# A change to a kernel

A Trainium2 kernel in raw Bass for eight cores. Each change is traced through the code before it is run; then its result is given, and at the end why.

## The inputs

From the reference program:

~~~python
D_MODEL = 1024
BATCH = 16
SEQ = 2048
DEPTH = 1
GLA_HEADS = 4
GLA_DK = D_MODEL // 2
GLA_DV = D_MODEL
GLA_HK = GLA_DK // GLA_HEADS
GLA_HV = GLA_DV // GLA_HEADS
GLA_RANK = 16
GLA_TAU = 16.0
GLA_CHUNK = 64
LOG_DECAY_FLOOR = -1.25
GMLP_WIDTH = D_MODEL
GMLP_GROUPS = 8
GMLP_GC = GMLP_WIDTH // GMLP_GROUPS
GMLP_CHUNK = 128
EPS = 1e-6
IN_SPLITS = (GLA_DK, GLA_DK, GLA_DV, GLA_DV, GLA_RANK, GLA_RANK,
             GMLP_WIDTH, GMLP_WIDTH, GMLP_WIDTH, D_MODEL, D_MODEL)
IN_WIDTH = sum(IN_SPLITS)
def setup_inputs(seed: int = 0) -> dict:
    key = jax.random.key(seed)
    ks = jax.random.split(key, 20)
    D = D_MODEL
    nrm = lambda k, shape, s: jax.random.normal(k, shape, dtype=jnp.float32) * s
    return {
        'x': nrm(ks[0], (BATCH, SEQ, D), 1.0),
        'c': nrm(ks[1], (BATCH, D), 1.0),
        'norm_g': 1.0 + nrm(ks[2], (DEPTH, D), 0.02),
        'w_ada': nrm(ks[3], (DEPTH, D, 3 * D), 0.5 * D ** -0.5),
        'b_ada': nrm(ks[4], (DEPTH, 3 * D), 0.02),
        'w_in': nrm(ks[5], (DEPTH, D, IN_WIDTH), D ** -0.5),
        'alpha_fw_w': nrm(ks[6], (DEPTH, GLA_RANK, GLA_DK), GLA_RANK ** -0.5),
        'alpha_fw_b': nrm(ks[7], (DEPTH, GLA_DK), 0.1),
        'alpha_bw_w': nrm(ks[8], (DEPTH, GLA_RANK, GLA_DK), GLA_RANK ** -0.5),
        'alpha_bw_b': nrm(ks[9], (DEPTH, GLA_DK), 0.1),
        'gla_norm_g': 1.0 + nrm(ks[10], (DEPTH, GLA_HEADS, GLA_HV), 0.02),
        'gmlp_ln_g': 1.0 + nrm(ks[11], (DEPTH, GMLP_WIDTH), 0.02),
        'gmlp_ln_b': nrm(ks[12], (DEPTH, GMLP_WIDTH), 0.02),
        'gmlp_ws': nrm(ks[13], (DEPTH, GMLP_GROUPS, GMLP_CHUNK, GMLP_CHUNK), GMLP_CHUNK ** -0.5),
        'gmlp_bs': 1.0 + nrm(ks[14], (DEPTH, GMLP_GROUPS, GMLP_CHUNK), 0.02),
        'w_br_gla': nrm(ks[15], (DEPTH, GLA_DV, D), GLA_DV ** -0.5),
        'w_br_gmlp': nrm(ks[16], (DEPTH, GMLP_WIDTH, D), GMLP_WIDTH ** -0.5),
        'w_out': nrm(ks[17], (DEPTH, D, D), D ** -0.5),
        'final_g': 1.0 + nrm(ks[18], (D,), 0.02),
    }
~~~

## The kernel

This version passes the check below. Parts that the changes do not touch are left out, as marked.

~~~python
from contextlib import ExitStack
import math
import numpy as np
import concourse.bass as bass
import concourse.mybir as mybir
from concourse.bass_utils import run_bass_kernel_spmd
F32 = mybir.dt.float32
BF16 = mybir.dt.bfloat16
I32 = mybir.dt.int32
AF = mybir.ActivationFunctionType
ALU = mybir.AluOpType
NCORES = 8
D = 1024
SEQ = 2048
NSEQ = 2
ST = 256
NST = NSEQ * SEQ // ST
PER = SEQ // ST
# ... lines 19 to 21 left out
C_Q, C_K, C_V, C_ZG, C_RAF, C_RAB, C_U, C_VS, C_ZM, C_MGLA, C_MGMLP = (
    0, 512, 1024, 2048, 3072, 3088, 3104, 4128, 5152, 6176, 7200)
H = (slice(0, 512), slice(512, 1024))
# ... lines 25 to 28 left out
def build_program():
    nc = bass.Bass("TRN2", target_bir_lowering=False)
    def din(name, shape, dt=F32):
        return nc.dram_tensor(name, list(shape), dt, kind="ExternalInput").ap()
# ... lines 33 to 44 left out
    w_brg = din("w_br_gla", [D, D])
    w_brm = din("w_br_gmlp", [D, D])
    w_out = din("w_out", [D, D])
# ... lines 48 to 53 left out
    out = nc.dram_tensor("out", [NSEQ * SEQ, D], F32, kind="ExternalOutput").ap()
    hts = nc.dram_tensor("s_hts", [NST, 128, 8 * ST], BF16, kind="Internal").ap()
    vsc = nc.dram_tensor("s_v", [NST, 128, 2 * D], BF16, kind="Internal").ap()
# ... lines 57 to 63 stand in the diff
    with ExitStack() as top:
        def sem(name):
            return top.enter_context(nc.semaphore(name))
        def sems(prefix, names):
            return [sem(prefix + n) for n in names.split()]
        def sb(stack, name, shape, dtype, n=None):
            if n is None:
                return stack.enter_context(nc.sbuf_tensor(name, list(shape), dtype))
            return [stack.enter_context(nc.sbuf_tensor("%s_%d" % (name, i), list(shape), dtype)) for i in range(n)]
        def flat(t):
            return t[:].rearrange("p a b -> p (a b)")
        P = [top.enter_context(nc.psum_tensor("ps%d" % i, [128, 1024], F32)) for i in range(4)]
        PB = [p[:, :].bitcast(BF16) for p in P]
        class Own:
            def __init__(self, s):
                self.sem, self.n = s, 0
            def mark(self, ins):
                ins.then_inc(self.sem, 1)
                self.n += 1
        own_a, own_d, own_p = Own(sem("act_own")), Own(sem("dve_own")), Own(sem("pool_own"))
        Wvs, Wu, Wv, Wzm, Wqk, Wst = [sb(top, "W%d" % i, [128, 8, 1024], BF16) for i in range(6)]
# ... lines 85 to 87 left out
        gngT = sb(top, "gngT", [128, 8], F32)
# ... lines 89 to 91 left out
        BB = sb(top, "BB", [128, 8, 128], F32)
        lngT = sb(top, "lngT", [128, 8], F32)
        G1T = sb(top, "G1T", [128, 8, NSEQ], F32)
# ... lines 95 to 104 stand in the diff
        def st1(q):
            return q // PER, (q // PER) * PER + PER - 1 - q % PER
        def xrows(g, k):
            return x[g * ST + k * 128:g * ST + (k + 1) * 128, :]
        xn = sb(top, "xn", [128, 2, D], BF16)
        ss = sb(top, "ss", [128, 2], F32, 2)
        hT = sb(top, "hT", [128, 8, ST], BF16, 2)
        RA4 = sb(top, "RA4", [98, ST], BF16)
        L = [sb(top, "L" + dn, [128, 16, 65], F32) for dn in "fb"]
        C = [sb(top, "C" + dn, [128, 16, 65], F32) for dn in "fb"]
# ... lines 115 to 118 left out
        T = sb(top, "T", [128, D], F32)
        Sb = sb(top, "Sb", [128, D], BF16, 2)
        G = sb(top, "G", [128, D], F32, 2)
        st = sb(top, "st", [128, 2, 12], F32)
        mv = sb(top, "mv", [128, 2, 2], F32)
        vsn = sb(top, "vsn", [128, 2, D], BF16)
        gu = sb(top, "gu", [128, 2, D], F32)
        prodT = sb(top, "prodT", [128, 2, D], BF16)
# ... lines 127 to 133 stand in the diff
        lnbT = sb(top, "lnbT", [128, 8], F32)
        lorow = sb(top, "lorow", [98, 1], F32)
        i2 = sb(top, "i2", [2, 2], F32)
        wa = [flat(w).bitcast(F32)[:, k * 2 * D:(k + 1) * 2 * D] for w in (Wst, Wqk) for k in range(2)]
        mod = flat(gu)[0:2, :]
        bada2 = flat(qk).bitcast(F32)[0:2, :]
        A4 = [flat(prodT).bitcast(F32)[0:98, dn * 512:(dn + 1) * 512] for dn in range(2)]
        ws32 = T[:].rearrange("p (a b) -> p a b", a=8)
        msk32 = flat(ktok).bitcast(F32)
        ones32 = Sb[0][:].bitcast(F32)[:, 0:128]
        (p_ra, p_vs, p_kt, p_zf, p_zb, p_kv, p_u, p_v, p_zm, p_h, p_sg, p_q, p_k, p_gt) = sems(
            "p_", "ra vs kt zf zb kv u v zm h sg q k gt")
        (a_ss, a_vs, a_kt, a_ex, a_ln, a_s, a_u, a_lr, a_E, a_eg, a_zm, a_v) = sems(
# ... lines 147 to 172 stand in the diff
        sz = [flat(BB), flat(C[1])[:, 0:D]]
        og = [flat(wsT), mask65[:, 0:D]]
# ... lines 175 to 188 stand in the diff
        def q_of(g):
            return g // PER * PER + PER - 1 - g % PER
        def load_h(e, s):
# ... lines 192 to 198 left out
            e.dma_start(out=flat(hT[s % 2]), in_=hts[s]).then_inc(ld_h[s % 2], 16)
        def load_pr(e, s):
            e.wait_ge(st_pr, 16 * (q_of(s) + 1))
# ... lines 202 to 205 left out
            e.dma_start(out=flat(prodT2[s % 2]), in_=prs[s]).then_inc(ld_pr[s % 2], 16)
        def load_qk(e, s):
            e.wait_ge(st_qk, 16 * (q_of(s) + 1))
# ... lines 209 to 215 stand in the diff
            e.wait_ge(st_v[q % 2], 16 * (q // 2 + 1))
            if s >= 1:
                e.wait_ge(r_o, 2 * s)
# ... lines 219 to 222 left out
            e.dma_start(out=flat(vb2), in_=vsc[s]).then_inc(ld_v, 16)
        def load_sb(e, s):
# ... lines 225 to 228 left out
            for k in range(2):
                if (2 * s + k) % (2 * PER) != 2 * PER - 1:
# ... lines 231 to 233 left out
        def sp_setup(e):
            e.dma_start(out=scT[:], in_=cT[:, :, :]).then_inc(ld_sc, 16)
            for kc in range(8):
                if kc >= 4:
                    e.wait_ge(wa_mm, kc - 3)
# ... lines 239 to 245 stand in the diff
                    for dn in range(2):
                        e.dma_start(out=A4[dn], in_=A4_d[dn][:, :]).then_inc(ld_a4, 16)
                    e.dma_start(out=lorow[:], in_=lo_d[:, :]).then_inc(ld_a4, 16)
            e.dma_start(out=ws32, in_=wsT_d[:, :, :]).then_inc(b_in, 16)
            e.dma_start(out=flat(BB), in_=bs_d[0:1, :].broadcast_to([128, D])).then_inc(b_in, 16)
            e.dma_start(out=lnbT[:], in_=lnbT_d[:, :]).then_inc(b_in, 16)
            e.dma_start(out=lngT[:], in_=lngT_d[:, :]).then_inc(b_in, 16)
            e.dma_start(out=gngT[:], in_=gngT_d[:, :]).then_inc(b_in, 16)
            e.dma_start(out=msk32, in_=mskb_d[:, :]).then_inc(m_msk, 16)
        def sp_phase1(e):
# ... lines 256 to 262 stand in the diff
                e.dma_start(out=sbs[2 * st1(q)[1] + 1 - k], in_=Sb[(n - 1) % 2][:]).then_inc(st_sb[(n - 1) % 2], 16)
            def gate_load(kc):
                e.dma_start(out=stage[:, kc % 3, :], in_=w_ada[kc * 128:(kc + 1) * 128, 2 * D:3 * D]
                            ).then_inc(ld_ga[kc % 3], 16)
# ... lines 267 to 272 stand in the diff
            x_load(1)
            ht_store(0)
            for s in range(NST + 1):
                q = s - 1
                if q >= 0:
                    g = st1(q)[1]
                    if q % PER:
                        sb_store(q, 0)
                    e.wait_ge(d_kf, q + 1)
                    e.dma_start(out=qks[g], in_=flat(qk)).then_inc(st_qk, 16)
                if s + 2 < NST:
                    e.wait_ge(d_xn, s + 2)
                    x_load(s + 2)
                if s == NST - 1:
# ... lines 287 to 292 stand in the diff
                    e.wait_ge(p_u, 2 * NST)
                    w_load(Wu, W_MM, W_MM)
                if s == GATE_S - 1:
                    for kc in range(3):
                        gate_load(kc)
                    e.dma_start(out=grow, in_=b_ada[0:1, 2 * D:3 * D].broadcast_to([2, D])).then_inc(ld_bg, 16)
                if s == GATE_S:
                    for kc in range(3, 8):
                        e.wait_ge(p_gt, kc - 2)
                        gate_load(kc)
                    e.wait_ge(d_gt, 1)
# ... lines 304 to 313 stand in the diff
                    w_load(Wzm, W_BG, W_BG)
                    load_v(e, 0)
                    load_sb(e, 0)
                if s < NST:
                    g = st1(s)[1]
                    e.wait_ge(a_v, 2 * s + 2)
                    e.dma_start(out=vsc[g], in_=flat(vb[s % 2])).then_inc(st_v[s % 2], 16)
                if s == NST - 1:
                    e.wait_ge(p_v, 2 * NST)
                    w_load(Wv, W_BM, W_BM)
                if s < NST:
# ... lines 325 to 337 stand in the diff
                    if s + 1 < NST:
                        load_h(e, s + 1)
                        load_pr(e, s + 1)
                    for k in range(2):
# ... lines 342 to 362 stand in the diff
        def pool_setup(e):
            e.dma_start(out=ident[:], in_=ident_d[:, :]).then_inc(ld_id, 16)
            e.dma_start(out=mask65[:], in_=scan_d[0:1, :].broadcast_to([128, 1040])).then_inc(ld_id, 16)
            for blk in range(3):
                e.dma_start(out=Wra[:, :, 32 * blk:32 * blk + 32],
                            in_=w_in_v[:, :, C_RAF:C_RAF + 32]).then_inc(ld_wra, 16)
            e.memset(RA4[96:98, :], -1.0).then_inc(g_init, 1)
            e.wait_ge(g_init, 1)
            for dn in range(2):
                e.memset(flat(L[dn]), 0.0).then_inc(g_init, 1)
            e.memset(ones32, 1.0).then_inc(g_init, 1)
            e.memset(zero[:], 0.0).then_inc(g_init, 1)
            e.wait_ge(wa_ld[2], 32)
            for w, c0, s in ((Wvs, C_VS, ld_wvs), (Wu, C_U, ld_wu), (Wv, C_V, ld_wv), (Wzm, C_ZM, ld_wzm),
# ... lines 377 to 420 stand in the diff
                e.wait_ge(wa_ld[kc % 4], 16 * (kc // 4 + 1))
                for n in range(4):
                    ins = e.matmul(P[n // 2][0:2, H[n % 2]], lhsT=scT[:, kc, :], rhs=wa[kc % 4][:, n * 512:(n + 1) * 512],
                                   start=(kc == 0), stop=(kc == 7), skip_group_check=True)
                ins.then_inc(wa_mm, 1)
        def pe_mod(e):
            e.wait_ge(ld_c, 48)
            e.wait_ge(m_row, 2)
# ... lines 429 to 431 left out
            ins.then_inc(m_t, 1)
        def pe_rowsum(e):
            e.wait_ge(b_in, 80)
            e.wait_ge(g_init, 4)
            e.wait_ge(m_tr, 2)
# ... lines 437 to 439 left out
            ins.then_inc(b_rs, 1)
# ... lines 441 to 453 left out
        def pe_phase1(e):
# ... lines 455 to 489 left out
            for s in range(NST):
# ... lines 491 to 557 left out
                if s < NST:
# ... lines 559 to 561 left out
                    if s == 0:
                        e.wait_ge(b_wsb, 1)
                    sg(d, 0)
                    if s == 0:
                        e.wait_ge(ld_wqk, 16)
                    e.wait_ge(a_zm, 2 * s + 1)
                    fm(b, Wqk, h, 0).then_inc(p_q, 1)
                    if q >= 0 and has_kv(q, 1):
                        e.wait_ge(d_T, n_kv(q))
                    else:
                        e.wait_ge(a_v, 2 * s + 1)
# ... lines 573 to 578 stand in the diff
            def tm(pr, W, h, k):
                for n in range(2):
                    for kc in range(8):
                        ins = e.matmul(P[pr][:, H[n]], lhsT=h[:, kc, k * 128:(k + 1) * 128], rhs=W[:, kc, H[n]],
                                       start=(kc == 0), stop=(kc == 7))
                return ins
            def fm(pr, W, h, c0):
                for m in range(4):
                    for kc in range(8):
                        ins = e.matmul(P[pr][:, m * ST:(m + 1) * ST],
                                       lhsT=W[:, kc, c0 + m * 128:c0 + (m + 1) * 128], rhs=h[:, kc, :],
# ... lines 590 to 625 left out
            for s in range(NST + 1):
# ... lines 627 to 643 left out
                elif s < NST:
                    e.wait_ge(ld_qk, 16 * (s + 1))
                    e.wait_ge(v_bg, 2 * j + 1)
                    attn(a, 0)
                    e.wait_ge(v_bg, 2 * j + 2)
                    attn(c, 1)
                    e.wait_ge(v_bm, 2 * j + 1)
                    trans_kf()
                    e.wait_ge(ld_h[s % 2], 16 * (s // 2 + 1))
                    e.wait_ge(v_bm, 2 * j + 2)
                    tm(b, Wst, h, 0).then_inc(r_zg, 1)
                if s < NST:
# ... lines 656 to 658 left out
                    e.wait_ge(v_cp, 2 * s + 1)
                    e.wait_ge(ld_sb, 16 * (2 * (s + 1) - (s + 1) // PER))
                    gla_out(s, 0)
# ... lines 662 to 669 stand in the diff
                        e.wait_ge(v_bg, 2 * j + 2)
                    e.wait_ge(v_mrg, 2 * j + 2)
                    tm(c, Wqk, mrgT, 0).then_inc(r_wo, 1)
                if s < NST:
                    if has_kv(s, 1):
                        e.wait_ge(v_T, n_state(s, 0) + 1)
                        kv(s, 1)
                    e.wait_ge(v_cp, 2 * s + 2)
                    e.wait_ge(b_zg, 2 * s + 1)
                    gla_out(s, 1)
                if j >= 0:
                    if s < NST:
                        e.wait_ge(v_T, n_kv(s))
                    else:
                        e.wait_ge(v_bm, 2 * j + 1)
                    tm(d, Wqk, mrgT, 1).then_inc(r_wo, 1)
                if s < NST:
                    if j >= 0:
                        e.wait_ge(v_wo, 2 * j + 1)
                    tm(c, Wst, h, 1).then_inc(r_zg, 1)
                    if s == 0:
                        e.wait_ge(ld_w2[W_ML], 16)
                    e.wait_ge(v_og, 2 * s + 1)
# ... lines 693 to 715 left out
                    e.wait_ge(b_mm, 2 * s + 1)
                    fm(c, Wzm, ogT, 512).then_inc(r_bg, 1)
                    if s == 0:
                        e.wait_ge(ld_w2[W_BM], 16)
                    e.wait_ge(ld_pr[s % 2], 16 * (s // 2 + 1))
                    e.wait_ge(b_mm, 2 * s + 2)
                    fm(d, Wv, prodT2[s % 2], 0).then_inc(r_bm, 1)
                    fm(b, Wv, prodT2[s % 2], 512).then_inc(r_bm, 1)
        def act_setup(e):
            e.wait_ge(ld_sc, 16)
            e.activation(out=scT[:], in_=scT[:], func=AF.Silu).then_inc(sc_rdy, 1)
        def act_phase1(e):
            def state(q, k):
# ... lines 729 to 732 left out
                e.activation(out=Sb[(n - 1) % 2][:], in_=T[:], func=AF.Copy).then_inc(a_s, 1)
            def sumsq(q):
                if q >= 1:
# ... lines 736 to 742 stand in the diff
                e.wait_ge(own_a.sem, own_a.n)
                e.activation(out=ss[q % 2][:], in_=ss[q % 2][:], func=AF.Exp, scale=-0.5).then_inc(a_ss, 1)
            def gelu_vs(s, k):
                e.wait_ge(p_vs, 2 * s + k + 1)
                if s >= 1:
                    e.wait_ge(d_sg, 2 * (s - 1) + k + 1)
                e.activation(out=G[k][:], in_=P[b][:, :], func=AF.Gelu).then_inc(a_vs, 1)
            def gelu_u(s, n):
                e.wait_ge(p_u, 2 * s + n + 1)
                if s >= 1:
                    e.wait_ge(d_sg, 2 * (s - 1) + n + 1)
                e.activation(out=gu[:, n, :], in_=P[(d, a)[n]][:, :], func=AF.Gelu).then_inc(a_u, 1)
# ... lines 755 to 760 left out
            def decays(s, dn):
                lo, sg_ = dir_off[dn]
                e.wait_ge(d_sc, 2 * s + dn + 1)
                src = C[dn][:, :, lo:lo + 64]
# ... lines 765 to 771 left out
            for s in range(NST + 1):
# ... lines 773 to 806 left out
                if s < NST:
# ... lines 808 to 812 left out
                    own_a.mark(e.activation(out=mv[:, :, 1], in_=mv[:, :, 1], func=AF.Ln, bias=EPS))
                    e.wait_ge(own_a.sem, own_a.n)
                    e.activation(out=mv[:, :, 1], in_=mv[:, :, 1], func=AF.Exp, scale=-0.5).then_inc(a_lr, 1)
                    decays(s, 0)
                    decays(s, 1)
                    g = st1(s)[1]
                    e.activation(out=egf[:, g, :], in_=tot[0][:], func=AF.Exp)
                    e.activation(out=egb[:, g, :], in_=tot[1][:], func=AF.Exp).then_inc(a_eg, 1)
                    for n in range(2):
# ... lines 822 to 827 stand in the diff
                e.wait_ge(r_at, 2 * s + k + 1)
                if s >= 1:
# ... lines 830 to 833 left out
            def silu_zg(s, k):
                e.wait_ge(r_zg, 2 * s + k + 1)
                if s >= 1:
                    e.wait_ge(v_og, 2 * (s - 1) + k + 1)
                else:
                    e.wait_ge(d_sg, 2 * NST)
                    e.wait_ge(d_kb, NST)
                e.activation(out=sz[k][:], in_=P[(b, c)[k]][:, :], func=AF.Silu).then_inc(b_zg, 1)
            def state(s, k):
                n = n_state(s, k)
                e.wait_ge(v_Ts, n)
                if 2 * s + k >= 2:
                    e.wait_ge(r_o, 2 * s + k - 1)
                else:
                    e.wait_ge(st_sb[0], 16 * (PER * 2 - 1))
                    e.wait_ge(st_sb[1], 16 * (PER * 2 - 1))
# ... lines 850 to 852 left out
            def sumsq_o(s, k):
# ... lines 854 to 859 left out
                for h4 in range(4):
                    own_a.mark(e.activation(out=og[k][:, h4 * 256:(h4 + 1) * 256],
                                            in_=P[(a, b)[k]][:, h4 * 256:(h4 + 1) * 256], func=AF.Square,
                                            accum_out=sso[:, 4 * k + h4:4 * k + h4 + 1]))
            for s in range(NST + 1):
                j = s - 1
                if s < NST:
# ... lines 867 to 873 left out
                    e.activation(out=flat(ktok), in_=PB[d][:, 0:1024], func=AF.Copy).then_inc(b_kt, 1)
# ... lines 875 to 878 left out
                    e.wait_ge(own_a.sem, own_a.n)
                    own_a.mark(e.activation(out=sso[:], in_=sso[:], func=AF.Ln, scale=1.0 / 256, bias=EPS))
                    e.wait_ge(own_a.sem, own_a.n)
                    e.activation(out=sso[:], in_=sso[:], func=AF.Exp, scale=-0.5).then_inc(b_ro, 1)
                    if s + 1 < NST and (s + 1) % PER:
                        state(s + 1, 0)
                    silu_zg(s, 1)
# ... lines 886 to 896 stand in the diff
                        e.wait_ge(r_ml, 2 * s + n + 1)
                        if s >= 1:
                            e.wait_ge(v_mrg, 2 * (s - 1) + n + 1)
# ... lines 900 to 902 left out
                        e.activation(out=tl[n][:], in_=P[(a, d)[n]][:, :], func=AF.Tanh, scale=0.5).then_inc(b_ml, 1)
# ... lines 904 to 908 left out
                    e.activation(out=flat(ogT), in_=PB[b][:, :], func=AF.Copy).then_inc(b_ot, 1)
                    for n in range(2):
# ... lines 911 to 916 stand in the diff
                    own_a.mark(e.activation(out=ssx[:], in_=ssx[:], func=AF.Ln, scale=1.0 / D, bias=EPS))
                    e.wait_ge(own_a.sem, own_a.n)
                    e.activation(out=ssx[:], in_=ssx[:], func=AF.Exp, scale=-0.5).then_inc(b_rx, 1)
        def dve_setup(e):
            e.wait_ge(ld_a4, 48)
            for dn in range(2):
                own_d.mark(e.tensor_copy(out=alpha4[dn][0:98, :], in_=A4[dn]))
            e.wait_ge(own_d.sem, own_d.n)
            for dn in range(2):
                e.tensor_tensor(out=alpha4[dn][64:96, :], in0=A4[dn][64:96, :], in1=alpha4[dn][64:96, :],
                                op=ALU.subtract).then_inc(m_alpha, 1)
                e.scalar_tensor_tensor(out=alpha4[dn][96:98, :], in0=alpha4[dn][96:98, :],
                                       scalar=lorow[96:98, 0:1], in1=A4[dn][96:98, :], op0=ALU.mult,
                                       op1=ALU.subtract).then_inc(m_alpha, 1)
        def dve_mod(e):
            e.wait_ge(ld_c, 48)
            e.wait_ge(wa_mm, 8)
            for n in range(2):
                e.tensor_tensor(out=mod[:, n * 1024:(n + 1) * 1024], in0=P[n][0:2, :],
                                in1=bada2[:, n * 1024:(n + 1) * 1024], op=ALU.add).then_inc(m_row, 1)
            e.wait_ge(m_t, 1)
# ... lines 938 to 951 left out
        def dve_phase1(e):
# ... lines 953 to 969 left out
            def mults(s, kinds, pr):
                for kind, dn, ex, sm in kinds:
                    ins = e.tensor_tensor(out=qk[:, kind, :].rearrange("p (m t) -> p m t", t=64),
# ... lines 973 to 975 left out
            def decay(s, dn):
# ... lines 977 to 982 left out
                e.wait_ge(own_d.sem, own_d.n)
# ... lines 984 to 986 left out
                e.wait_ge(own_d.sem, own_d.n)
                lo = dir_off[dn][0]
                first = C[dn][:].rearrange("p (m two) t -> p m two t", two=2)[:, :, 0, lo:lo + 64]
                e.tensor_tensor(out=first, in0=first,
                                in1=tot[dn][:].rearrange("p (m two) -> p m two", two=2)[:, :, 0:1].broadcast_to(
                                    [128, 8, 64]), op=ALU.subtract).then_inc(d_sc, 1)
            def stats(s, k):
# ... lines 994 to 996 left out
                for n in range(2):
                    own_d.mark(e.bn_stats(out=st[:, k, 6 * n:6 * n + 6], in_=G[k][:, H[n]]))
                e.wait_ge(own_d.sem, own_d.n)
                e.bn_aggr(out=mv[:, k, :], in_=st[:, k, :]).then_inc(d_bn, 1)
            def norm_x(q):
                e.wait_ge(a_ss, q + 1)
# ... lines 1003 to 1009 stand in the diff
                seq = st1(q)[0]
                e.wait_ge(p_h, q + 1)
# ... lines 1012 to 1014 left out
                for kc in range(8):
                    ins = e.tensor_scalar(out=hT[q % 2][:, kc, :], in0=PB[d][:, kc * ST:(kc + 1) * ST],
                                          scalar1=G1T[:, kc, seq:seq + 1], scalar2=SHT[:, kc, seq:seq + 1],
                                          op0=ALU.mult, op1=ALU.add)
                ins.then_inc(d_h, 1)
            def gu_zm(s, n):
                e.wait_ge(a_zm, 2 * s + n + 1)
                e.wait_ge(a_u, 2 * s + n + 1)
                e.tensor_tensor(out=gu[:, n, :], in0=gu[:, n, :], in1=G[n][:], op=ALU.mult).then_inc(d_gz, 1)
            def gating(s, n):
                e.wait_ge(p_sg, 2 * s + n + 1)
                e.wait_ge(d_gz, 2 * s + n + 1)
                for g4 in range(4):
                    m = 4 * n + g4
                    gv = G[n][:, g4 * ST:(g4 + 1) * ST].rearrange("p (k t) -> p k t", t=128)
                    ins = e.scalar_tensor_tensor(
# ... lines 1031 to 1102 left out
        def dve_phase2(e):
            def copy_b(s, k):
                e.wait_ge(b_A, 2 * s + k + 1)
                e.copy_predicated(out=A[k][:], mask=mskb[:], data=P[(a, c)[k]][:, 512:1024]).then_inc(v_cp, 1)
            def scale_T(s, k):
# ... lines 1108 to 1113 left out
                ins.then_inc(v_Ts, 1)
            def add_T(s, k):
# ... lines 1116 to 1120 left out
                if s % PER == 0 and k == 0:
                    e.tensor_copy(out=T[:], in_=P[d][:, :]).then_inc(v_T, 1)
                else:
                    e.tensor_tensor(out=T[:], in0=P[d][:, :], in1=T[:], op=ALU.add).then_inc(v_T, 1)
                e.wait_ge(v_T, n_state(s, k) + 1)
            def residual(j, k):
# ... lines 1127 to 1133 stand in the diff
                if s >= 1:
                    e.wait_ge(r_ot, s)
                for h4 in range(4):
                    hc = slice(h4 * 256, (h4 + 1) * 256)
                    ins = e.scalar_tensor_tensor(out=og[k][:, hc], in0=P[(a, b)[k]][:, hc],
                                                 scalar=sso[:, 4 * k + h4:4 * k + h4 + 1], in1=sz[k][:, hc],
                                                 op0=ALU.mult, op1=ALU.mult)
                ins.then_inc(v_og, 1)
            def merge(s, n):
                e.wait_ge(r_bm, 2 * s + n + 1)
                e.wait_ge(b_mm, 2 * s + n + 1)
                e.scalar_tensor_tensor(out=tmm[n][:], in0=tmm[n][:], scalar=1.0, in1=P[(d, b)[n]][:, :],
                                       op0=ALU.add, op1=ALU.mult).then_inc(v_bm, 1)
                e.wait_ge(v_bm, 2 * s + n + 1)
                if s >= 1:
                    e.wait_ge(r_wo, 2 * s)
                else:
                    e.wait_ge(st_v[1], 16 * NST // 2)
# ... lines 1152 to 1158 stand in the diff
                    copy_b(s, 0)
                    copy_b(s, 1)
                    add_T(s, 0)
# ... lines 1162 to 1168 left out
                if s < NST:
                    gate_o(s, 0)
                    gate_o(s, 1)
                    for n in range(2):
                        e.wait_ge(r_bg, 2 * s + n + 1)
                        e.wait_ge(b_ml, 2 * s + n + 1)
                        e.scalar_tensor_tensor(out=tl[n][:], in0=tl[n][:], scalar=1.0, in1=P[(a, c)[n]][:, :],
# ... lines 1176 to 1184 stand in the diff
                    merge(s, 1)
        with nc.Block("all") as block:
            @block.sync
            def _(e):
# ... lines 1189 to 1192 left out
            def _(e):
# ... lines 1194 to 1196 left out
            def _(e):
# ... lines 1198 to 1201 left out
            def _(e):
# ... lines 1203 to 1206 left out
            def _(e):
# ... lines 1208 to 1220 left out
def make_in_maps(inp):
# ... lines 1222 to 1229 left out
    shared = dict(
# ... lines 1231 to 1243 left out
        w_out=f(inp["w_out"]).reshape(D, D),
# ... lines 1245 to 1263 left out
~~~

## The check

Each version is built for the chip and then run in the instruction-level simulator with its race detector on. The run must end, and the outputs must be finite and agree with the reference within bounds. A version can fail by a data race, a semaphore race, a deadlock, NaN or inf, wrong values, a read of memory that it has not written, or a refusal by the build. The simulator fills memory that was never written with NaN and refuses most reads of bytes that still belong to an earlier tile.

## Change 1, to the kernel above

~~~diff
--- before.py
+++ after.py
@@ -57,7 +57,7 @@
     qks = nc.dram_tensor("s_qk", [NST, 128, 4 * D], BF16, kind="Internal").ap()
     prs = nc.dram_tensor("s_pr", [NST, 128, 8 * ST], BF16, kind="Internal").ap()
     sbs = nc.dram_tensor("s_sb", [2 * NST, 128, D], BF16, kind="Internal").ap()
-    wst = nc.dram_tensor("s_wst", [7, 128, 8 * D], BF16, kind="Internal").ap()
+    wst = nc.dram_tensor("s_wst", [6, 128, 8 * D], BF16, kind="Internal").ap()
     gates = nc.dram_tensor("s_gate", [2, D], F32, kind="Internal").ap()
     W_ZG, W_ML, W_MM, W_BM, W_BG, W_O = range(6)
     w_in_v = w_in.rearrange("(kc p) n -> p kc n", p=128)
@@ -95,10 +95,11 @@
         SHT = sb(top, "SHT", [128, 8, NSEQ], F32)
         mask65 = sb(top, "mask65", [128, 1040], BF16)
         egb = sb(top, "egb", [128, NST, 16], F32)
-        xt = sb(top, "xt", [128, D], F32, 2)
+        xts = sb(top, "xt", [128, 2, D], F32)
+        xt = [xts[:, k, :] for k in range(2)]
         scT = sb(top, "scT", [128, 8, NSEQ], F32)
-        (ld_c, ld_a4, ld_id, ld_wra, ld_wvs, ld_wu, ld_wv, ld_wzm, ld_wqk, ld_sc, sc_rdy, wa_mm, m_row, m_t, m_tr, b_rs,
-         b_in, b_wsb, b_bb, m_alpha, m_msk) = sems("", "ld_c ld_a4 ld_id ld_wra ld_wvs ld_wu ld_wv ld_wzm ld_wqk ld_sc sc_rdy "
+        (ld_c, ld_a4, ld_id, ld_wra, ld_wvs, ld_wu, ld_wv, ld_wzm, ld_wqk, ld_wk, ld_sc, sc_rdy, wa_mm, m_row, m_t, m_tr, b_rs,
+         b_in, b_wsb, b_bb, m_alpha, m_msk) = sems("", "ld_c ld_a4 ld_id ld_wra ld_wvs ld_wu ld_wv ld_wzm ld_wqk ld_wk ld_sc sc_rdy "
                                                   "wa_mm m_row m_t m_tr b_rs b_in b_wsb b_bb m_alpha m_msk")
         wa_ld = [sem("wa_ld%d" % i) for i in range(4)]
         x_ld = [sem("x_ld%d" % i) for i in range(2)]
@@ -127,7 +128,7 @@
         zero = sb(top, "zero", [128, 1], F32)
         warm = sb(top, "warm", [128, NST], F32)
         stage = flat(Wst).bitcast(F32).rearrange("p (k n) -> p k n", n=D)
-        grow, gateB = stage[0:2, 3, :], stage[:, 0, :]
+        grow = stage[0:2, 3, :]
         fin = [stage[:, 1, :], stage[:, 2, :]]
         fout = [flat(Wst)[:, 6 * D:7 * D], flat(Wst)[:, 7 * D:8 * D]]
         ngT = sb(top, "ngT", [128, 8], F32)
@@ -147,26 +148,24 @@
             "a_", "ss vs kt ex ln s u lr E eg zm v")
         (d_ra, d_kb, d_kf, d_q, d_bn, d_xn, d_T, d_Ts, d_sc, d_vsn, d_h, d_sp, d_sg, d_gz, d_gt) = sems(
             "d_", "ra kb kf q bn xn T Ts sc vsn h sp sg gz gt")
-        g_init, g_fold = sems("g_", "init fold")
+        g_init, a_fold = sems("", "g_init a_fold")
         st_qk, st_pr, st_gt, ld_bg, ld_gB, st_w = sems("", "st_qk st_pr st_gt ld_bg ld_gB st_w")
         st_sb, st_hT, st_v, ld_ga = [[sem("%s%d" % (n, i)) for i in range(k)] for n, k in
                                      (("st_sb", 2), ("st_hT", 2), ("st_v", 2), ("ld_ga", 3))]
         ld_f, st_f = [[sem("%s%d" % (n, i)) for i in range(2)] for n in ("ld_f", "st_f")]
         ld_w2 = sems("ld_w2", "zg ml mm bm bg wo")
         GATE_S = 2
-        folds = ([(w_brg, kc, W_BG) for kc in range(8)] + [(w_out, kc, W_O) for kc in range(8)]
-                 + [(w_out, kc, W_O + 1) for kc in range(8)])
-        FOLD_S, FOLD_N = 4, 3
+        FOLD_S = 4
         dir_off = ((1, 1), (0, -1))
         def n_kv(q):
             return 15 * (q // PER) + min(2 * (q % PER) + 2, 15)
         def has_kv(q, k):
             return k == 0 or q % PER != PER - 1
-        qk2 = flat(gu).bitcast(BF16).rearrange("p (k n) -> p k n", k=4)
+        qk2 = flat(xts).bitcast(BF16).rearrange("p (k n) -> p k n", k=4)
         vb2 = vb[0]
         SbL = vsn
         prodT2 = [flat(L[i]).bitcast(BF16)[:, 0:2 * D].rearrange("p (k t) -> p k t", t=ST) for i in range(2)]
-        xt2 = [xt[0], xt[1], G[0], G[1]]
+        xt2 = [G[0][:], G[1][:], gu[:, 0, :], gu[:, 1, :]]
         fg = flat(xn).bitcast(F32)
         Sf = Sb
         A = alpha4
@@ -175,14 +174,14 @@
         ogT = flat(C[0]).bitcast(BF16)[:, 0:2 * D].rearrange("p (k t) -> p k t", t=ST)
         tl = [flat(qk).bitcast(F32)[:, i * D:(i + 1) * D] for i in range(2)]
         mrgT = flat(vb[1]).rearrange("p (k t) -> p k t", t=ST)
-        junk = prodT
+        gateB = flat(prodT).bitcast(F32)
         tmm = sb(top, "tmm", [128, D], F32, 2)
         sso = sb(top, "sso", [128, 8], F32)
         ssx = sb(top, "ssx", [128, 2], F32)
         (r_at, r_kt, r_zg, r_kv, r_o, r_wo, r_ml, r_ot, r_mm, r_bg, r_bm) = sems(
             "r_", "at kt zg kv o wo ml ot mm bg bm")
         (b_A, b_kt, b_zg, b_s, b_ro, b_x, b_ml, b_ot, b_mm, b_rx) = sems("b_", "A kt zg s ro x ml ot mm rx")
-        (v_cp, v_T, v_Ts, v_wo, v_og, v_bg, v_bm, v_mrg, v_fin) = sems("v_", "cp T Ts wo og bg bm mrg fin")
+        (v_cp, v_T, v_Ts, v_wo, v_xr, v_og, v_bg, v_bm, v_mrg, v_fin) = sems("v_", "cp T Ts wo xr og bg bm mrg fin")
         ld_fg, ld_qk, ld_v, ld_sb = sems("", "ld_fg ld_qk ld_v ld_sb")
         ld_h, ld_pr, ld_x, st_o = [[sem("%s%d" % (n, i)) for i in range(k)] for n, k in
                                    (("ld_h", 2), ("ld_pr", 2), ("ld_x", 4), ("st_o", 4))]
@@ -209,7 +208,7 @@
             if s >= 1:
                 e.wait_ge(r_o, 2 * s)
             else:
-                e.wait_ge(d_sg, 2 * NST)
+                e.wait_ge(d_xn, NST)
             e.dma_start(out=flat(qk2), in_=qks[s]).then_inc(ld_qk, 16)
         def load_v(e, s):
             q = q_of(s)
@@ -239,7 +238,7 @@
                 e.dma_start(out=wa[kc % 4], in_=w_ada[kc * 128:(kc + 1) * 128, 0:2 * D]).then_inc(wa_ld[kc % 4], 16)
                 if kc == 3:
                     for k in range(2):
-                        e.dma_start(out=xt[k][:], in_=xrows(st1(0)[1], k)).then_inc(x_ld[k], 16)
+                        e.dma_start(out=xt[k], in_=xrows(st1(0)[1], k)).then_inc(x_ld[k], 16)
                     e.dma_start(out=bada2, in_=b_ada[0:1, 0:2 * D].broadcast_to([2, 2 * D])).then_inc(ld_c, 16)
                     e.dma_start(out=ngT[:], in_=ngT_d[:, :]).then_inc(ld_c, 16)
                     e.dma_start(out=i2[:], in_=i2_d[:, :]).then_inc(ld_c, 16)
@@ -256,7 +255,7 @@
             def x_load(q):
                 g = st1(q)[1]
                 for k in range(2):
-                    e.dma_start(out=xt[k][:], in_=xrows(g, k)).then_inc(x_ld[k], 16)
+                    e.dma_start(out=xt[k], in_=xrows(g, k)).then_inc(x_ld[k], 16)
             def sb_store(q, k):
                 n = n_state(q, k)
                 e.wait_ge(a_s, n)
@@ -267,6 +266,13 @@
             def ht_store(q):
                 e.wait_ge(d_h, q + 1)
                 e.dma_start(out=hts[st1(q)[1]], in_=flat(hT[q % 2])).then_inc(st_hT[q % 2], 16)
+            def fold_load(kc):
+                if kc >= 2:
+                    e.wait_ge(a_fold, kc - 1)
+                e.dma_start(out=fin[kc % 2], in_=w_brg[kc * 128:(kc + 1) * 128, :]).then_inc(ld_f[kc % 2], 16)
+            def fold_store(kc):
+                e.wait_ge(a_fold, kc + 1)
+                e.dma_start(out=wst[W_BG][:, kc * D:(kc + 1) * D], in_=fout[kc % 2]).then_inc(st_f[kc % 2], 16)
             def w_load(slot, k, w):
                 e.dma_start(out=flat(slot), in_=wst[w]).then_inc(ld_w2[k], 16)
             e.wait_ge(d_xn, 1)
@@ -287,6 +293,7 @@
                     e.wait_ge(p_vs, 2 * NST)
                     w_load(Wvs, W_ML, W_ML)
                     load_h(e, 0)
+                    load_qk(e, 0)
                 if q >= 0:
                     sb_store(q, 1)
                 if s == NST - 1:
@@ -304,10 +311,18 @@
                     e.dma_start(out=gates[:, :], in_=grow).then_inc(st_gt, 16)
                 if s + 1 < NST:
                     ht_store(s + 1)
+                if FOLD_S <= s < FOLD_S + 8:
+                    fold_store(s - FOLD_S)
+                if s == GATE_S + 1:
+                    e.wait_ge(st_gt, 16)
+                    fold_load(0)
+                    fold_load(1)
+                if FOLD_S <= s < FOLD_S + 6:
+                    fold_load(s - FOLD_S + 2)
                 if s == NST - 2:
-                    e.wait_ge(st_w, 64)
+                    e.wait_ge(st_w, 80)
                     for k in range(2):
-                        e.wait_ge(st_f[k], 16 * len(folds) // 2)
+                        e.wait_ge(st_f[k], 64)
                     w_load(Wst, W_ZG, W_ZG)
                 if s == NST - 1:
                     e.wait_ge(p_zm, 2 * NST)
@@ -325,13 +340,14 @@
                     e.wait_ge(d_sg, 2 * s + 2)
                     e.dma_start(out=prs[g], in_=flat(prodT)).then_inc(st_pr, 16)
                 if s == NST - 1:
-                    load_qk(e, 0)
                     e.wait_ge(p_k, NST)
                     w_load(Wqk, W_O, W_O)
         def sp_phase2(e):
             load_pr(e, 0)
             e.wait_ge(p_h, NST)
             e.dma_start(out=fg[:], in_=fin_g[0:1, :].broadcast_to([128, D])).then_inc(ld_fg, 16)
+            e.wait_ge(st_pr, 16 * NST)
+            e.dma_start(out=gateB, in_=gates[0:1, :].broadcast_to([128, D])).then_inc(ld_gB, 16)
             for s in range(NST + 1):
                 j = s - 1
                 if s < NST:
@@ -342,21 +358,21 @@
                         r = (2 * s + k) % 4
                         if s >= 2:
                             e.wait_ge(st_o[r], 16 * (s // 2))
-                        elif s == 1:
+                        elif s == 0:
                             e.wait_ge(d_sg, 2 * NST)
-                        e.dma_start(out=xt2[r][:], in_=xrows(s, k)).then_inc(ld_x[r], 16)
+                        e.dma_start(out=xt2[r], in_=xrows(s, k)).then_inc(ld_x[r], 16)
                     if s + 1 < NST:
                         load_qk(e, s + 1)
                         load_v(e, s + 1)
                         load_sb(e, s + 1)
                 if s == PER:
-                    e.wait_ge(r_wo, 2 * PER)
-                    e.dma_start(out=flat(Wqk), in_=wst[W_O + 1]).then_inc(ld_w2[W_O], 16)
+                    e.wait_ge(v_wo, 2 * PER)
+                    e.dma_start(out=gateB, in_=gates[1:2, :].broadcast_to([128, D])).then_inc(ld_gB, 16)
                 if j >= 0:
                     for k in range(2):
                         e.wait_ge(v_fin, 2 * j + k + 1)
                         r = (2 * j + k) % 4
-                        e.dma_start(out=out[j * ST + k * 128:j * ST + (k + 1) * 128, :], in_=xt2[r][:]
+                        e.dma_start(out=out[j * ST + k * 128:j * ST + (k + 1) * 128, :], in_=xt2[r]
                                     ).then_inc(st_o[r], 16)
             for r in range(4):
                 e.wait_ge(st_o[r], 16 * NST // 2)
@@ -377,44 +393,20 @@
                              (Wqk, C_Q, ld_wqk)):
                 if w is Wqk:
                     e.wait_ge(wa_mm, 8)
-                e.dma_start(out=w[:], in_=w_in_v[:, :, c0:c0 + 1024]).then_inc(s, 16)
+                    for n in range(2):
+                        e.dma_start(out=w[:, :, H[n]], in_=w_in_v[:, :, c0 + n * 512:c0 + (n + 1) * 512]
+                                    ).then_inc((s, ld_wk)[n], 16)
+                else:
+                    e.dma_start(out=w[:], in_=w_in_v[:, :, c0:c0 + 1024]).then_inc(s, 16)
         def pool_phase1(e):
-            def fold_load(k):
-                src, kc, _ = folds[k]
-                e.dma_start(out=fin[k % 2], in_=src[kc * 128:(kc + 1) * 128, :]).then_inc(ld_f[k % 2], 16)
-            def fold(k):
-                src, kc, dst = folds[k]
-                e.wait_ge(ld_f[k % 2], 16 * (k // 2 + 1))
-                if k >= 2:
-                    e.wait_ge(st_f[k % 2], 16 * (k // 2))
-                if dst == W_BG:
-                    by = gngT[:, kc:kc + 1].broadcast_to([128, D])
-                else:
-                    e.wait_ge(ld_gB, 16 * (dst - W_O + 1))
-                    by = gateB
-                e.tensor_tensor(out=fout[k % 2], in0=fin[k % 2], in1=by, op=ALU.mult).then_inc(g_fold, 1)
-                e.wait_ge(g_fold, k + 1)
-                e.dma_start(out=wst[dst][:, kc * D:(kc + 1) * D], in_=fout[k % 2]).then_inc(st_f[k % 2], 16)
-                if k + 2 < len(folds):
-                    fold_load(k + 2)
-            for s in range(NST):
+            for s in range(1, 6):
+                w, src = ((W_ML, w_in_v[:, :, C_MGLA:C_MGLA + 1024]),
+                          (W_MM, w_in_v[:, :, C_MGMLP:C_MGMLP + 1024]),
+                          (W_BM, w_brm.rearrange("(kc p) n -> p kc n", p=128)),
+                          (W_ZG, w_in_v[:, :, C_ZG:C_ZG + 1024]),
+                          (W_O, w_out.rearrange("(kc p) n -> p kc n", p=128)))[s - 1]
                 e.wait_ge(p_u, 2 * s + 1)
-                if 1 <= s < 5:
-                    w, src = ((W_ML, w_in_v[:, :, C_MGLA:C_MGLA + 1024]),
-                              (W_MM, w_in_v[:, :, C_MGMLP:C_MGMLP + 1024]),
-                              (W_BM, w_brm.rearrange("(kc p) n -> p kc n", p=128)),
-                              (W_ZG, w_in_v[:, :, C_ZG:C_ZG + 1024]))[s - 1]
-                    e.dma_start(out=wst[w].rearrange("p (a b) -> p a b", a=8), in_=src).then_inc(st_w, 16)
-                if s == FOLD_S - 1:
-                    e.wait_ge(st_gt, 16)
-                    fold_load(0)
-                    fold_load(1)
-                    e.dma_start(out=gateB, in_=gates[0:1, :].broadcast_to([128, D])).then_inc(ld_gB, 16)
-                if s >= FOLD_S:
-                    for k in range(FOLD_N * (s - FOLD_S), min(FOLD_N * (s - FOLD_S + 1), len(folds))):
-                        fold(k)
-                        if k == 15:
-                            e.dma_start(out=gateB, in_=gates[1:2, :].broadcast_to([128, D])).then_inc(ld_gB, 16)
+                e.dma_start(out=wst[w].rearrange("p (a b) -> p a b", a=8), in_=src).then_inc(st_w, 16)
         def pe_setup(e):
             e.wait_ge(sc_rdy, 1)
             for kc in range(8):
@@ -573,6 +565,8 @@
                     sg(c, 1)
                     e.wait_ge(a_zm, 2 * s + 2)
                     tm(a, Wv, h, 1).then_inc(p_v, 1)
+                    if s == 0:
+                        e.wait_ge(ld_wk, 16)
                     e.wait_ge(d_sp, 2 * s + 1)
                     fm(d, Wqk, h, 512).then_inc(p_k, 1)
         def pe_phase2(e):
@@ -662,8 +656,6 @@
                 if j >= 0:
                     if j == 0:
                         e.wait_ge(ld_w2[W_O], 16)
-                    if j == PER:
-                        e.wait_ge(ld_w2[W_O], 32)
                     if s < NST:
                         e.wait_ge(v_cp, 2 * s + 2)
                     else:
@@ -736,7 +728,7 @@
                     e.wait_ge(p_h, q)
                 for k in range(2):
                     e.wait_ge(x_ld[k], 16 * (q + 1))
-                    own_a.mark(e.activation(out=xn[:, k, :], in_=xt[k][:], func=AF.Square, accum_out=ss[q % 2][:, k:k + 1]))
+                    own_a.mark(e.activation(out=xn[:, k, :], in_=xt[k], func=AF.Square, accum_out=ss[q % 2][:, k:k + 1]))
             def rstd(q):
                 e.wait_ge(own_a.sem, own_a.n)
                 own_a.mark(e.activation(out=ss[q % 2][:], in_=ss[q % 2][:], func=AF.Ln, scale=1.0 / D, bias=EPS))
@@ -822,6 +814,13 @@
                         e.wait_ge(p_zm, 2 * s + n + 1)
                         e.wait_ge(d_vsn, 2 * s + n + 1)
                         e.activation(out=G[n][:], in_=P[(b, a)[n]][:, :], func=AF.Silu).then_inc(a_zm, 1)
+                    if FOLD_S <= s < FOLD_S + 8:
+                        kc = s - FOLD_S
+                        e.wait_ge(ld_f[kc % 2], 16 * (kc // 2 + 1))
+                        if kc >= 2:
+                            e.wait_ge(st_f[kc % 2], 16 * (kc // 2))
+                        e.activation(out=fout[kc % 2], in_=fin[kc % 2], func=AF.Identity, scale=gngT[:, kc:kc + 1]
+                                     ).then_inc(a_fold, 1)
                     v_evac(s, 1)
         def act_phase2(e):
             def a_copy(s, k):
@@ -886,11 +885,9 @@
                 if j >= 0:
                     if j >= 1:
                         e.wait_ge(v_fin, 2 * j)
-                    else:
-                        e.wait_ge(st_pr, 16 * NST)
                     for k in range(2):
-                        e.wait_ge(v_wo, 2 * j + k + 1)
-                        own_a.mark(e.activation(out=junk[:, k, :], in_=xt2[(2 * j + k) % 4][:], func=AF.Square,
+                        e.wait_ge(v_xr, 2 * j + k + 1)
+                        own_a.mark(e.activation(out=tmm[k][:].bitcast(BF16)[:, 0:D], in_=xt2[(2 * j + k) % 4], func=AF.Square,
                                                 accum_out=ssx[:, k:k + 1]))
                 if s < NST:
                     for n in range(2):
@@ -911,6 +908,7 @@
                         e.wait_ge(r_mm, 2 * s + n + 1)
                         if s >= 1:
                             e.wait_ge(v_mrg, 2 * (s - 1) + n + 1)
+                        e.wait_ge(own_a.sem, own_a.n)
                         e.activation(out=tmm[n][:], in_=P[(c, d)[n]][:, :], func=AF.Tanh, scale=0.5).then_inc(b_mm, 1)
                 if j >= 0:
                     e.wait_ge(own_a.sem, own_a.n)
@@ -1003,7 +1001,7 @@
                 if q >= 1:
                     e.wait_ge(p_h, q)
                 for k in range(2):
-                    ins = e.tensor_scalar(out=xn[:, k, :], in0=xt[k][:], scalar1=ss[q % 2][:, k:k + 1], scalar2=None,
+                    ins = e.tensor_scalar(out=xn[:, k, :], in0=xt[k], scalar1=ss[q % 2][:, k:k + 1], scalar2=None,
                                           op0=ALU.mult)
                 ins.then_inc(d_xn, 1)
             def h_evac(q):
@@ -1127,7 +1125,11 @@
                 r = (2 * j + k) % 4
                 e.wait_ge(r_wo, 2 * j + k + 1)
                 e.wait_ge(ld_x[r], 16 * (j // 2 + 1))
-                e.tensor_tensor(out=xt2[r][:], in0=P[(c, d)[k]][:, :], in1=xt2[r][:], op=ALU.add).then_inc(v_wo, 1)
+                e.wait_ge(ld_gB, 16 * (j // PER + 1))
+                e.wait_ge(v_mrg, 2 * j + k + 1)
+                e.tensor_tensor(out=tmm[k][:], in0=P[(c, d)[k]][:, :], in1=gateB, op=ALU.mult).then_inc(v_wo, 1)
+                e.wait_ge(v_wo, 2 * j + k + 1)
+                e.tensor_tensor(out=xt2[r], in0=tmm[k][:], in1=xt2[r], op=ALU.add).then_inc(v_xr, 1)
             def gate_o(s, k):
                 e.wait_ge(b_ro, s + 1)
                 e.wait_ge(b_zg, 2 * s + k + 1)
@@ -1152,7 +1154,6 @@
                     e.wait_ge(p_kv, n_kv(NST - 1))
                 e.tensor_tensor(out=flat(mrgT)[:, n * 1024:(n + 1) * 1024], in0=tmm[n][:], in1=tl[n][:], op=ALU.add
                                 ).then_inc(v_mrg, 1)
-            e.wait_ge(ld_fg, 16)
             for s in range(NST + 1):
                 j = s - 1
                 if s < NST:
@@ -1176,9 +1177,11 @@
                                                op0=ALU.add, op1=ALU.mult).then_inc(v_bg, 1)
                 if j >= 0:
                     e.wait_ge(b_rx, j + 1)
+                    if j == 0:
+                        e.wait_ge(ld_fg, 16)
                     for k in range(2):
                         r = (2 * j + k) % 4
-                        e.scalar_tensor_tensor(out=xt2[r][:], in0=xt2[r][:], scalar=ssx[:, k:k + 1], in1=fg[:],
+                        e.scalar_tensor_tensor(out=xt2[r], in0=xt2[r], scalar=ssx[:, k:k + 1], in1=fg[:],
                                                op0=ALU.mult, op1=ALU.mult).then_inc(v_fin, 1)
                 if s < NST:
                     merge(s, 0)
~~~

### Trace

1. The hunks, in order.
- `wst` has 6 slots instead of 7.
- The two `xt` tensors become one `xts` [128,2,D] with two views. `ld_wk` is new.
- `gateB` moves from `stage[:,0,:]` to `flat(prodT).bitcast(F32)`. `folds` is removed, and `a_fold` replaces `g_fold`.
- `qk2` moves from `gu` to `xts`. `xt2` becomes G[0], G[1], gu[:,0], gu[:,1].
- `junk` goes; the squares write `tmm`. `v_xr` is new.
- `load_qk(0)` waits `d_xn` and is issued earlier.
- SP gets `fold_load` and `fold_store`, ACT does the fold, and Pool stages five weights.
- The Wqk load is split in two halves.
- The `W_O+1` reload is removed; `residual` multiplies by `gateB`.
- The `ld_fg` wait moves later.

2. Sizes and types. `xts` is 2·1024 fp32 per partition, 8192 B, which as bf16 is 4 x 1024, the size of `qks[s]`. `prodT` is 2·1024 bf16, 4096 B, so `gateB` is [128,1024] fp32. No SBUF tensor grows. `wst` indices run 0 to 5 (`W_O` = 5) and `W_O + 1` is gone. The printed semaphore lists come to roughly 150 of the 256 on the core, of which some are reserved.

3. Wqk split. Half 0 takes columns 0:512 under `ld_wqk`, half 1 takes 512:1024 under `ld_wk`. `fm(b, Wqk, h, 0)` follows `ld_wqk` 16 and `fm(d, Wqk, h, 512)` follows the new `ld_wk` 16. Both loads come after `wa_mm` 8, so the `wa` views in Wqk are finished with. They cast fp32 to bf16 from the Pool queue; the Trainium skill's DMA page ties casts to SWDGE, which this is.

4. Fold loads. Can fin (stage rows 1, 2) overwrite live gate rows, or fout (row 3) overwrite `grow`? SP waits `st_gt` 16 at s=3 before `fold_load(0)`. That store was issued after `d_gt`, the end of the gate computation. ACT writes fout only after `ld_f`, so it comes after the `grow` store. The lines producing `d_gt` are left out, but the previous Pool version entered the same rows from the same wait, `st_gt` 16.

5. Fold counts.
- s=4: ACT kc=0 waits `ld_f[0]` 16 and raises `a_fold` to 1. SP stores 0, then `fold_load(2)` waits `a_fold` 1, so fin[0] has been read.
- s=6: kc=2 waits `ld_f[0]` 32 and `st_f[0]` 16, so fout[0] has left.
- s=9: `fold_load(7)` waits `a_fold` 6.
- s=11: kc=7 waits `ld_f[1]` 64 and `st_f[1]` 48.
Each `st_f` ends at 64, matching the wait at s=14. At most one load per `ld_f` slot and one store per `st_f` slot is in flight, so no partial counts mix. `AF.Identity` takes a [128,1] scale, a legal pointer operand, and `gngT` is ordered by PE's `b_in` 80 before the `p_zm` matmuls ACT waits on just ahead of the fold.

6. Can SP's `a_fold` wait close a cycle? ACT's fold in iteration s sits just before `v_evac(s, 1)`. SP already waits `a_v` 2s+2, which comes after that on ACT, a few lines later in the same iteration. What SP issues between those two places is the fold traffic: `fold_load(s-2)` feeds ACT two iterations on, and loads 0 and 1 go out at s=3. No wait of ACT at s needs an SP instruction placed after `fold_store`.

7. Weight staging. Pool s=1..5 issues five DMAs: `st_w` totals 80, and SP waits 80 at s=14. All `w_load`s come at or after that wait. `W_O` is now plain `w_out`.

8. `load_qk(0)` at SP s=15. Its target was last read by `norm_x(15)`, whose `d_xn` reaches 16; ACT's Square of the same x precedes it through `a_ss`. x_load(15) was issued at s=13, and `ht_store(15)` at s=14 already waited `d_h` 16. `st_qk` 128 is for q=7. No hang. Later trips wait `r_o` 2s as before.

9. Lost transitivity. `ld_qk` formerly also meant `d_sg` 32 had passed. Could PE at s=0 of phase 2 now reach a PSUM bank that gating is still reading? The s=0 branch of `pe_phase2` is left out, so the banks' first waits cannot be seen. Of the visible s=0 users, `silu_zg` waits `d_sg` itself, and `x` and `gateB` loads have their own waits. This stays open, unproven either way.

10. New `xt2` homes. At s=0 SP waits `d_sg` 32 before loading G[0] and G[1]; gu rows at s=1 follow on the same queue. Gating is the last printed reader of G, and the gu product feeds it. s=2, r=0 waits `st_o[0]` 16, the store of j=0 issued at s=1. s=15, r=2 waits `st_o[2]` 112: seven stores, j=1..13. These slots hold.

11. `gateB` contents. The first load waits `st_pr` 256, so all prodT stores have left. The second, at s=8, waits `v_wo` 16, incremented by residual(7,1) after its read. j=8 waits `ld_gB` 32. Does SP stall a needed load there? It has already issued h, pr, qk, v and sb for 9 and x for 8; residual(7,1) needs x for 7 and `r_wo` 16, which PE raises in its s=8 trip using loads already issued.

12. `tmm` sharing. For j: merge reads tmm (`v_mrg` 2j+k+1), residual waits that, writes tmm and raises `v_wo`, waits it, adds, and raises `v_xr`. ACT's Square waits `v_xr`, then overwrites tmm as bf16. The next tanh into tmm waits the new `own_a` count, which includes both squares. Every step of the chain has a wait, the DVE read-after-write too, which that engine does not give for free. The STT on xt2 comes after `b_rx`, hence after `v_xr`.

13. `v_wo` now fires after the PSUM read, which is what PE's `v_wo` 2j+1 wait before `tm(c, Wst, h, 1)` needs. One PSUM input per VectorE instruction is respected.

14. Values. Scaling w_out's columns by the gate equals scaling the product by `gateB`, sequence 0 for j<8 and 1 after. Any half factor inside `gates` carries over. The `fg` read follows `ld_fg` 16, now placed just before it.

15. Weighing. No printed line gives a fault. The riskiest new access is `tmm`, used for the gated product, for square scratch and for tanh; `e.wait_ge(own_a.sem, own_a.n)` before the tanh closes it. The remaining doubt is step 9's unseen branch, which would show as a race. The forecast is a pass.

Verdict before the run: it passes the check (chance of passing: 80 in 100).

### Result

The version passed the check. It also gave the right result on a Trainium2 chip.

## Why change 1 passed

A near version failed with a semaphore race:

~~~text
SemaphoreRace: PE (I-1138) waits for semaphore $111 ld_wqk >= 16, which can be met by Pool (I-807) (incremented it to 16) and also by Pool (I-808) (incremented it to 32): on hardware the wait may pass after either.
~~~

From that version to this one:

~~~diff
--- before.py
+++ after.py
@@ -99,6 +99,6 @@
         xt = [xts[:, k, :] for k in range(2)]
         scT = sb(top, "scT", [128, 8, NSEQ], F32)
-        (ld_c, ld_a4, ld_id, ld_wra, ld_wvs, ld_wu, ld_wv, ld_wzm, ld_wqk, ld_sc, sc_rdy, wa_mm, m_row, m_t, m_tr, b_rs,
-         b_in, b_wsb, b_bb, m_alpha, m_msk) = sems("", "ld_c ld_a4 ld_id ld_wra ld_wvs ld_wu ld_wv ld_wzm ld_wqk ld_sc sc_rdy "
+        (ld_c, ld_a4, ld_id, ld_wra, ld_wvs, ld_wu, ld_wv, ld_wzm, ld_wqk, ld_wk, ld_sc, sc_rdy, wa_mm, m_row, m_t, m_tr, b_rs,
+         b_in, b_wsb, b_bb, m_alpha, m_msk) = sems("", "ld_c ld_a4 ld_id ld_wra ld_wvs ld_wu ld_wv ld_wzm ld_wqk ld_wk ld_sc sc_rdy "
                                                   "wa_mm m_row m_t m_tr b_rs b_in b_wsb b_bb m_alpha m_msk")
         wa_ld = [sem("wa_ld%d" % i) for i in range(4)]
@@ -395,5 +395,6 @@
                     e.wait_ge(wa_mm, 8)
                     for n in range(2):
-                        e.dma_start(out=w[:, :, H[n]], in_=w_in_v[:, :, c0 + n * 512:c0 + (n + 1) * 512]).then_inc(s, 16)
+                        e.dma_start(out=w[:, :, H[n]], in_=w_in_v[:, :, c0 + n * 512:c0 + (n + 1) * 512]
+                                    ).then_inc((s, ld_wk)[n], 16)
                 else:
                     e.dma_start(out=w[:], in_=w_in_v[:, :, c0:c0 + 1024]).then_inc(s, 16)
@@ -566,5 +567,5 @@
                     tm(a, Wv, h, 1).then_inc(p_v, 1)
                     if s == 0:
-                        e.wait_ge(ld_wqk, 32)
+                        e.wait_ge(ld_wk, 16)
                     e.wait_ge(d_sp, 2 * s + 1)
                     fm(d, Wqk, h, 512).then_inc(p_k, 1)
@@ -1127,6 +1128,4 @@
                 e.wait_ge(ld_gB, 16 * (j // PER + 1))
                 e.wait_ge(v_mrg, 2 * j + k + 1)
-                if k == 0 and j >= 1:
-                    e.wait_ge(b_mm, 2 * j + 2)
                 e.tensor_tensor(out=tmm[k][:], in0=P[(c, d)[k]][:, :], in1=gateB, op=ALU.mult).then_inc(v_wo, 1)
                 e.wait_ge(v_wo, 2 * j + k + 1)
~~~

The likeliest break was the Wqk load, now two DMAs in flight together from the Pool queue. `then_inc((s, ld_wk)[n], 16)` gives each half its own counter. `fm(b, Wqk, h, 0)` follows `ld_wqk` 16, which only the first half can supply. `fm(d, Wqk, h, 512)` follows `ld_wk` 16, which only the second can.

The near version sent both halves to `s`, with PE waiting 16 and later 32. Its run reported that PE I-1138's wait for `ld_wqk >= 16` can be met by Pool I-807 (to 16) and by Pool I-808 (to 32). The two Pool instructions are the halves, n=0 and n=1: nothing else in the printed Pool code adds to `ld_wqk`, and the counts reported are 16 and 32. The deciding rule is in the message and in the Trainium skill's DMA page: a DMA's 16 counts come from engines finishing independently, so with two DMAs on one semaphore the second's early counts can fill 16 before the first has fully landed. On a chip `fm(b, Wqk, h, 0)` could then read unfinished weights (not run). The wait for the total, 32, was not the one blamed.

The near version's extra `b_mm` wait has no part in that message. Without it, `tmm` stays ordered: `merge` itself waits `b_mm` before it raises `v_mrg`, which `residual` awaits.

The trace in hindsight. The forecast was right. Step 3 decided it by pairing each Wqk half with its own semaphore and wait. It did not ask what one shared counter would do, although step 5 applied that test to `ld_f` and `st_f`. Step 12 soundly closed the `tmm` reuse. The counts were redone: 64 per `st_f`, 80 for `st_w`, 128 for `st_qk`, 112 for `st_o[2]`, 16 for `v_wo`; all hold. Steps 4, 9 and 14 rested partly on left-out lines. The pass settles step 9's open doubt for the checker, which reports no PSUM race at the start of phase 2; the chip's right result agrees but proves no ordering.

To carry over. When one load is split into several DMAs and a consumer waits for only the first part, check that no other part's DMA increments the semaphore of that wait, unless it is ordered after the wait or after the first part's increments.
